# A change to a kernel

A Trainium2 kernel in raw Bass. Each change is traced through the code before it is run; then its result is given, and at the end why.

## The inputs

From the reference program:

~~~python
D_MODEL = 1024
BATCH = 1
SEQ = 256
DEPTH = 1
DEC_BATCH = 1
DEC_SEQ = 512
PAST_LEN = 128
N_META = 16
EPS = 1e-6
D_FF = 2816
SSD_D_INNER = D_MODEL
SSD_HEADDIM = 64
SSD_HEADS = SSD_D_INNER // SSD_HEADDIM
SSD_GROUPS = 4
SSD_STATE = 128
SSD_CONV = 5
SSD_CHUNK = 128
SSD_GN = SSD_GROUPS * SSD_STATE
SSD_CONV_DIM = SSD_D_INNER + 2 * SSD_GN
HG_WIDTH = D_MODEL
HG_HEADDIM = 128
HG_HEADS = HG_WIDTH // HG_HEADDIM
HG_CHUNK = 64
IN_WIDTHS = (SSD_D_INNER, SSD_CONV_DIM, 2 * SSD_HEADS, HG_WIDTH, 2 * HG_WIDTH, HG_WIDTH, HG_WIDTH, 2 * D_MODEL)
IN_COLS = sum(IN_WIDTHS)
kernel_name = 'hybrid_ssd_hgrn2_bidir_encoder'
_drawn_inputs = setup_inputs
def setup_inputs(seed: int = 0) -> dict:
    key = jax.random.key(seed)
    ks = jax.random.split(key, 26)
    nrm = lambda k, shape, scale: jax.random.normal(k, shape, jnp.float32) * scale
    gain = lambda k, shape: 1.0 + 0.05 * jax.random.normal(k, shape, jnp.float32)
    dt0 = jnp.exp(jax.random.uniform(ks[0], (DEPTH, 2, SSD_HEADS), jnp.float32, np.log(1e-3), np.log(1e-1)))
    return {
        'x_prompt': nrm(ks[1], (BATCH, SEQ, D_MODEL), 1.0),
        'x_sample': nrm(ks[2], (DEC_BATCH, DEC_SEQ, D_MODEL), 1.0),
        'meta_tokens': nrm(ks[3], (N_META, D_MODEL), 1.0),
        'ffn1_norm': gain(ks[4], (DEPTH, D_MODEL)),
        'ffn1_w_gate_up': nrm(ks[5], (DEPTH, D_MODEL, 2 * D_FF), D_MODEL ** -0.5),
        'ffn1_w_down': nrm(ks[6], (DEPTH, D_FF, D_MODEL), D_FF ** -0.5),
        'mix_norm': gain(ks[7], (DEPTH, D_MODEL)),
        'w_in': nrm(ks[8], (DEPTH, D_MODEL, IN_COLS), D_MODEL ** -0.5),
        'ssd_conv_w': nrm(ks[9], (DEPTH, SSD_CONV, SSD_CONV_DIM), SSD_CONV ** -0.5),
        'ssd_conv_b': nrm(ks[10], (DEPTH, SSD_CONV_DIM), 0.02),
        'ssd_dt_bias': dt0 + jnp.log(-jnp.expm1(-dt0)),
        'ssd_a_log': jnp.log(jax.random.uniform(ks[11], (DEPTH, 2, SSD_HEADS), jnp.float32, 1.0, 16.0)),
        'ssd_d': gain(ks[12], (DEPTH, SSD_HEADS)),
        'ssd_norm': gain(ks[13], (DEPTH, SSD_D_INNER)),
        'ssd_w_proj': nrm(ks[14], (DEPTH, SSD_D_INNER, D_MODEL), SSD_D_INNER ** -0.5),
        'hg_lb_table': nrm(ks[15], (2, DEPTH + 1, HG_WIDTH), 0.1),
        'hg_norm': gain(ks[16], (DEPTH, HG_WIDTH)),
        'hg_w_proj': nrm(ks[17], (DEPTH, HG_WIDTH, D_MODEL), HG_WIDTH ** -0.5),
        'w_out': nrm(ks[18], (DEPTH, D_MODEL, D_MODEL), D_MODEL ** -0.5),
        'ffn2_norm': gain(ks[19], (DEPTH, D_MODEL)),
        'ffn2_w_gate_up': nrm(ks[20], (DEPTH, D_MODEL, 2 * D_FF), D_MODEL ** -0.5),
        'ffn2_w_down': nrm(ks[21], (DEPTH, D_FF, D_MODEL), D_FF ** -0.5),
        'final_norm': gain(ks[22], (D_MODEL,)),
    }
def setup_inputs(seed=0):
    import zlib
    import numpy as np
    out = dict(_drawn_inputs(seed))
    spreads = {}
    factors = {'ssd_conv_b': 3.891,
     'ssd_d': 5.606,
     'hg_lb_table': 8.0,
     'hg_norm': 4.17,
     'ffn2_norm': 3.323}
    for name, (base, spread) in spreads.items():
        noise = np.random.default_rng([zlib.crc32(name.encode()), seed]).standard_normal(out[name].shape)
        drawn = base * np.exp(spread * noise) if base else spread * noise
        out[name] = __import__('jax').numpy.asarray(drawn.astype(out[name].dtype))
    for name, factor in factors.items():
        out[name] = (out[name] * factor).astype(out[name].dtype)
    return out
~~~

## The kernel

This version passes the check below. Parts that the changes do not touch are left out, as marked.

~~~python
from contextlib import ExitStack
import concourse.bass as bass
from concourse import mybir
P = 128
F32 = mybir.dt.float32
F32R = mybir.dt.float32r
I32 = mybir.dt.int32
ALU = mybir.AluOpType
ACT = mybir.ActivationFunctionType
D = 1024
KT = D // P
D_FF = 2816
N_META, N_P, N_S = 16, 256, 512
NT = N_META + N_P + N_S
NX = N_P + N_S
HEADS, GROUPS, HPG, STATE, PD = 16, 4, 4, 128, 64
TAPS = 5
HH = 8
EPS = 1e-6
BANK = 512
PC = 2 * BANK - NT
SPLIT = NT - BANK
# ... lines 23 to 25 left out
FF_GROUPS = [(0, 8), (8, 7), (15, 7)]
# ... lines 27 to 31 left out
CP = N_P // P
CO_CHUNK = [N_META + P * c + (0 if c < CP else 2 + N_META) for c in range(NC)]
META = NC
FFN_JOBS = sum(2 * n + KT for _, n in FF_GROUPS)
J_DT = FFN_JOBS
# ... lines 37 to 39 left out
J_PB = J_HG + 5 * HH
J_WO = J_PB + 2 * KT
J_FF2 = J_WO + KT
# ... lines 43 to 45 left out
def lin(s, n=0, i=None):
    return s if i is None else i * n + s
# ... lines 48 to 51 left out
        self.eng, self.sem, self.n, self.stride, self.i, self.start = eng, sem, 0, 0, None, 0
    def add(self, ins):
        ins.then_inc(self.sem, 1)
        self.n += 1
    def wait(self, back=0):
        self.eng.wait_ge(self.sem, lin(self.n - back, self.stride, self.i))
# ... lines 58 to 63 left out
def build(nc, x_prompt, x_sample, meta_tokens, ffn1_norm, ffn1_w_gate_up, ffn1_w_down, mix_norm, w_in,
# ... lines 65 to 67 left out
    with ctx:
        def sb(name, shape, dt=F32, where=ctx):
            return where.enter_context(nc.sbuf_tensor(name, shape, dt))
        def sem(name):
            return ctx.enter_context(nc.semaphore(name))
        xh = sb("xh", [P, KT, NT], F32R)
        xl = sb("xl", [P, KT, NT], F32R)
        raw = [sb(f"raw{s}", [P, KT, P]) for s in range(2)]
        whi = [sb(f"whi{s}", [P, KT, P], F32R) for s in range(2)]
        wlo = [sb(f"wlo{s}", [P, KT, P], F32R) for s in range(2)]
        vec_a = sb("vec_a", [P, P])
        vec_b = sb("vec_b", [P, 6 * KT])
        ident = sb("ident", [P, P])
        ones = sb("ones", [P, P])
# ... lines 82 to 88 left out
        dtb = sb("dtb", [2 * HEADS, 1])
        alog = sb("alog", [2 * HEADS, 1])
# ... lines 91 to 98 left out
        drow = sb("drow", [P, HEADS])
        acc = sb("acc", [P, NT])
        sq = [sb(f"sq{s}", [P, NT]) for s in range(2)]
        rs = sb("rs", [P, NT])
        tmp = [sb(f"tmp{s}", [P, NT]) for s in range(2)]
        cw = vec_a[:, 0:(TAPS + 1) * 16].rearrange("p (k t) -> p k t", t=16)
        lbt = vec_a[:, 96:128].rearrange("p (d l t) -> p d l t", d=2, l=2)
        norm_w = {n: vec_b[:, KT * k:KT * (k + 1)] for k, n in enumerate(["ffn1", "mix", "ssd", "hg", "ffn2", "final"])}
        def scope(make):
            with ExitStack() as s:
                return make(lambda name, shape, dt=F32: sb(name, shape, dt, s))
# ... lines 110 to 119 stand in the diff
            ci=[new(f"ci{s}", [P, CI]) for s in range(2)], ca=new("ca", [P, CO]),
            co=[new(f"co{s}", [P, CO]) for s in range(4)], gw=new("gw", [P, TAPS + 1, 4]), gn=new("gn", [P, 2]),
            gd=new("gd", [P, HPG]), gdt=new("gdt", [P, NC, 2, HPG]), gw_t=new("gw_t", [P, NC + 1, 2, HPG]),
            gcd=new("gcd", [P, NC, 2, HPG]), gec=new("gec", [P, NC, 2, HPG]),
            gah=new("gah", [P, NC, 2, HPG]), gal=new("gal", [P, NC, 2, HPG]),
# ... lines 125 to 132 left out
        m_h = scope(lambda new: dict(
# ... lines 134 to 137 left out
            reset=new("reset", [P, NT + 1]), dec=[new(f"dec{d}", [P, 2 * NC]) for d in range(2)],
            lo=new("hlo", [P, 2, 2]), nw=new("hnw", [P, 1]), turn=new("turn", [P, NC]),
            vt=new("vt", [P, NC + 1, P]), kt=[new(f"kt{d}", [P, NC + 1, P]) for d in range(2)],
            prev=[new(f"hprev{d}", [P, 2 * NC, P]) for d in range(2)],
            am=[[new(f"am{s}{d}", [P, P]) for d in range(2)] for s in range(2)]))
# ... lines 143 to 149 stand in the diff
        yoff = m_s["prev"][0]
        zs, ys = [v[:, 0:NX] for v in sq], [v[:, 0:NX] for v in tmp]
        gate, prod = zs, ys
        back = [v[:, 0:NX] for v in (rs, acc)]
        hg, hq = zs, ys
        dif, osq = rs, acc[:, 0:NX]
        slot = [ctx.enter_context(nc.psum_tensor(f"slot{s}", [P, 2 * BANK], F32)) for s in range(2)]
        aux2 = [ctx.enter_context(nc.psum_tensor(f"aux{s}", [P, 2 * BANK], F32)) for s in range(2)]
        out_ps = slot + aux2
        aux = [aux2[b // 2][:, BANK * (b % 2):BANK * (b % 2 + 1)] for b in range(4)]
        h_spill = nc.dram_tensor("h_spill", (P, KT, NX), F32, kind="Internal").ap()
        m_spill = nc.dram_tensor("m_spill", (KT, P, NX), F32, kind="Internal").ap()
        vec_in = sem("vec_in")
        const_ok = sem("const_ok")
# ... lines 164 to 170 stand in the diff
        w_hi, w_lo, w_lod = sem("w_hi"), sem("w_lo"), sem("w_lod")
        dense_done = sem("dense_done")
        slot_free = [sem(f"slot_free{s}") for s in range(2)]
        a_hi_ok, a_ok = sem("a_hi_ok"), sem("a_ok")
# ... lines 175 to 180 stand in the diff
        dt_exp, dt_ok, dt_mm, dt_tok, dt_sum, dt_dec, dt_all = (
            sem(n) for n in ("dt_exp", "dt_ok", "dt_mm", "dt_tok", "dt_sum", "dt_dec", "dt_all"))
        z_ok, conv_ok, co_ok, tr_mm, tr_ok = (sem(n) for n in ("z_ok", "conv_ok", "co_ok", "tr_mm", "tr_ok"))
        gat_ok, xw_ok, up_mm, up_ok = sem("gat_ok"), sem("xw_ok"), sem("up_mm"), sem("up_ok")
        off_mm, off_ok, yoff_ok = sem("off_mm"), sem("off_ok"), sem("yoff_ok")
        rh_ok, rl_ok, seg_mm, exp_ok = sem("rh_ok"), sem("rl_ok"), sem("seg_mm"), sem("exp_ok")
        cb_mm, cbm_ok, wy_ok = sem("cb_mm"), sem("cbm_ok"), sem("wy_ok")
# ... lines 188 to 198 left out
        UP_BANK = [2, 3, 0, 1, 2]
# ... lines 200 to 202 left out
        def wait(eng, sem_, n, v, G):
            if G[1] is not None or v + n * G[0] > 0:
                eng.wait_ge(sem_, lin(v + n * G[0], n, G[1]))
# ... lines 206 to 209 left out
        X_TILES = [(meta_tokens, 0, N_META, 0)] + [(x_prompt[0], P * c, P, N_META + P * c) for c in range(CP)] + \
            [(x_sample[0], P * c, P, N_META + N_P + P * c) for c in range(NC - CP)]
        FFNS = [(0, f1, 0, ffn1_w_gate_up[0], ffn1_w_down[0]), (J_FF2, f2, N_META, ffn2_w_gate_up[0], ffn2_w_down[0])]
# ... lines 213 to 218 left out
        def low_ready(eng, s, n=0, i=None):
            if LOD0 <= s <= LOD1:
                eng.wait_ge(w_lod, lin(s - LOD0 + 1, n, i))
            else:
                eng.wait_ge(w_lo, lin(s + 1 - (LODS if s > LOD1 else 0), n, i))
        block = ctx.enter_context(nc.Block())
        @block.sync
        def _(sp):
            def load(src, k, s, n=0, i=None):
                if s >= 2:
                    low_ready(sp, s - 2, n, i)
# ... lines 230 to 252 stand in the diff
                    with sp.Fori(first, k) as i:
                        load(w_gu[:, at(i, P, f * P)], KT, jg if jg >= 2 else 2, 2, i if jg >= 2 else i - 1)
                        load(w_gu[:, at(i, P, f * P + D_FF)], KT, jg + 1 if jg >= 2 else 3, 2, i if jg >= 2 else i - 1)
                    with sp.Fori(0, KT // 2) as i:
                        for c in range(2):
                            load(w_down[P * f:P * (f + k), at(i, 2 * P, c * P)], k, jd + c, 2, i)
# ... lines 259 to 294 left out
        def _(pe):
            def job(k, hi, lo, c0, off, s, n=0, i=None, ready=None, late=False):
                b = s % 2
                low_ready(pe, s, n, i)
                pe.wait_ge(slot_free[b], lin(s // 2, n // 2, i))
                order = (((whi, hi), (wlo, hi)), ((whi, lo),)) if late else (((whi, hi), (whi, lo), (wlo, hi)),)
                for q, products in enumerate(order):
                    for t in range(k):
                        if ready:
                            if q == 0:
                                pe.wait_ge(ready[0], ready[2] + t)
                            if q == len(order) - 1:
                                low = ready[1]
                                if isinstance(low, list):
                                    pe.wait_ge(low[t % 2], (ready[2] - 1) // 2 + t // 2 + 1)
                                else:
                                    pe.wait_ge(low, ready[2] + t)
                        for p, (w, x) in enumerate(products):
                            for u, v in halves(c0):
                                mm = pe.matmul(slot[b][:, PC + u:PC + v], w[b][:, t, :], x[:, t, u + off:v + off],
                                               start=(t == 0 and p == 0 and q == 0),
# ... lines 316 to 353 stand in the diff
                pe.wait_ge(dt_ok, 2)
                for c in range(NC + 1):
                    k, t = (P, N_META + P * c) if c < NC else (N_META, 0)
                    for q, v in enumerate((dtf, daf)):
                        mm = pe.transpose(aux[0][0:k, 64 * c + 32 * q:64 * c + 32 * (q + 1)], v[:, t:t + k], ident[0:32, 0:32])
                mm.then_inc(dt_mm, 1)
# ... lines 360 to 369 left out
            def ssd_turn(G):
                wait(pe, co_ok, 4, 3, G)
                wait(pe, exp_ok, 2 * NC, 0, G)
                for n in range(NC + 2):
# ... lines 374 to 376 left out
                    for q in range(3):
                        mm = pe.transpose(aux[n % 2][0:k, P * q:P * (q + 1)], m_s["co"][q][:, t:t + k], ident[:, :])
                    mm.then_inc(tr_mm, 1)
            def ssd_states(G):
                wait(pe, yz_ok, 2 * NC, 0, G)
                wait(pe, tr_ok, NC + 2, NC + 2, G)
                for n, (d, c) in enumerate(S_UPD):
# ... lines 384 to 388 left out
                    mm = pe.matmul(aux[UP_BANK[n // 2]][:, h:h + 2 * P], m_s["xbt"][0:k, q, 2 * P:3 * P], xws[n][0:k, :],
# ... lines 390 to 395 left out
                for c in range(NC):
                    t = CO_CHUNK[c]
                    mm = pe.matmul(aux[2 + c // 4][:, P * (c % 4):P * (c % 4 + 1)], m_s["co"][2][:, t:t + P], m_s["co"][3][:, t:t + P],
                                   start=True, stop=True)
                mm.then_inc(cb_mm, 1)
                for c in range(NC):
# ... lines 402 to 404 left out
                    for d in range(2):
                        if not (d == 1 and c in (CP - 1, NC - 1)):
                            mm = pe.matmul(aux[c % 2][:, 2 * P * d:2 * P * (d + 1)], m_s["co"][3][:, t:t + P], m_s["prev"][d][:, c, :],
# ... lines 408 to 501 left out
            def hg_outputs(j, i=None):
                def within(p):
# ... lines 504 to 508 left out
                    for d in range(2):
                        mm = pe.matmul(aux[1 - p % 2][:, P * d:P * (d + 1)], m_h["q"][d][2][:, t:t + P], m_h["q"][d][1][:, t:t + P],
# ... lines 511 to 514 left out
                for p in range(NC):
# ... lines 516 to 522 left out
                    for u in range(2):
                        c, t = 2 * p + u, N_META + P * p + 64 * u
                        for d in range(2):
                            if d == 1 and c in (2 * CP - 1, 2 * NC - 1):
                                continue
                            mm = pe.matmul(out[:, 64 * u:64 * u + 64], m_h["prev"][d][:, c, :], m_h["q"][d][0][:, t:t + 64],
                                           start=False, stop=True, skip_group_check=True)
                    mm.then_inc(o_mm, 1)
            def hg_sums(j, i=None):
                pe.wait_ge(osq_ok, lin(j + 1, 2, i))
                for u, v in halves(N_META):
                    mm = pe.matmul(aux2[0][:, PC + u:PC + v], ones[:, :], osq[:, u - N_META:v - N_META], start=True, stop=True)
# ... lines 535 to 558 left out
            for c in range(2, 4):
                job(KT, m_b["hi"], m_b["lo"], N_META, -N_META, J_PB + c, ready=(pa_hi, pa_lo, KT + 1), late=(c == 2))
            with pe.Fori(1, KT // 2) as i:
                gated(J_PB, m_b["hi"], m_b["lo"], (pa_hi, pa_lo, KT + 1), i)
# ... lines 563 to 573 stand in the diff
                    if t == KT - 1:
                        mm.then_inc(out_mm, 1)
            for c in range(4, NC):
                pe.wait_ge(out_ok[c % 2], (c - 4) // 2 + 1)
                for t in range(KT):
                    u = N_META + P * c
                    mm = pe.transpose(out_ps[c % 4][:, P * t:P * (t + 1)], f2["h"][:, t, u:u + P], ident[:, :])
                mm.then_inc(out_mm, 1)
        @block.scalar
        def _(act):
# ... lines 584 to 590 stand in the diff
                act.wait_ge(dense_done, lin(s + 1, n, i))
                act.activation(dst, slot[s % 2][:, PC + c0:], func).then_inc(slot_free[s % 2], 1)
            def rms(r, c0):
                act.preload_act_table_set("natural_log")
                act.wait_ge(norm_mm, r + 1)
                act.activation(rs[:, c0:], aux2[0][:, PC + c0:], ACT.Ln, bias=eps[:, 0:1], scale=1.0 / D).then_inc(rs_ln, 1)
                act.wait_ge(rs_ln, r + 1)
                act.activation(rs[:, c0:], rs[:, c0:], ACT.Exp, scale=-0.5).then_inc(rs_ok, 1)
            def normed(r, c0):
                for t in range(KT):
# ... lines 601 to 607 stand in the diff
                    for c in range(2):
                        if not (end and c == 1):
                            split(s + c + 1, 2, i)
                        if last:
                            act.wait_ge(slot_free[(s + c) % 2], lin((s + c) // 2 + 1, 1, i))
                            t = c if i is not None else KT - 2 + c
                            square(m["h"][:, t, c0:] if i is None else m["h"][:, bass.ds(i * 2 + c, 1), c0:],
                                   c, r, c0, t, 2, i)
                if s + KT == JOBS:
                    with act.Fori(0, KT // 2 - 1) as i:
                        pair(s, i)
                    pair(s + KT - 2, None, True)
# ... lines 620 to 651 stand in the diff
            own.add(act.activation(e[:, :], m_dt[0][:, :], ACT.Abs))
            own.wait()
            act.activation(e[:, :], e[:, :], ACT.Exp, scale=-1.0).then_inc(dt_exp, 1)
            def dt_decays():
                act.wait_ge(dt_sum, 1)
                act.activation(w_t[:, 0:NC, :, :], aux[1][:, 0:192].rearrange("p (c d h) -> p c d h", d=2, h=HEADS), ACT.Exp).then_inc(dt_dec, 1)
                act.activation(cd_t[:, :, :, :], aux[1][:, 192:384].rearrange("p (c d h) -> p c d h", d=2, h=HEADS), ACT.Exp).then_inc(dt_dec, 1)
# ... lines 659 to 839 left out
            with act.Fori(1, KT // 2) as i:
                split(J_PB + 1, 4, i)
                sigmoid(J_PB, 0, i)
                split(J_PB + 2, 4, i)
                sigmoid(J_PB, 1, i)
                split(J_PB + 3, 4, i)
# ... lines 846 to 855 stand in the diff
                if c >= 2:
                    act.wait_ge(out_done[c % 2], 16 * (c // 2))
                act.activation(f2["io"][c % 2][:, :], out_ps[c % 4][:, :], ACT.Copy).then_inc(out_ok[1], 1)
        @block.vector
        def _(dve):
            own = Tally(dve, dve_step)
            def one(ins):
# ... lines 863 to 870 stand in the diff
                dve.memset(acc[:, :], 0.0).then_inc(acc_ok, 1)
            def normed(h, w, r, q, c0):
                dve.wait_ge(rs_ok, r + 1)
                def low(t):
                    dve.wait_ge(xh_ok, KT * q + t + 1)
                    dve.tensor_tensor(xl[:, t, c0:], nb[t % 4][:, c0:], xh[:, t, c0:].bitcast(F32), ALU.subtract).then_inc(xn_ok[1], 1)
                for t in range(KT):
                    if t >= 4:
                        dve.wait_ge(xn_ok[t % 2], KT // 2 * q + t // 2 - 1)
                    dve.scalar_tensor_tensor(nb[t % 4][:, c0:], h[:, t, c0:], norm_w[w][:, t:t + 1], rs[:, c0:],
                                             ALU.mult, ALU.mult).then_inc(tmp_ok, 1)
                    if t in (2, 4, 6):
                        low(t - 1)
                low(KT - 1)
            def down(m, c0, s, r, last, scale):
                with dve.Fori(0, KT // 2) as i:
                    for c in range(2):
                        j = s + c
                        hm = m["h"][:, bass.ds(i * 2 + c, 1), c0:]
                        dve.wait_ge(dense_done, lin(j + 1, 2, i))
# ... lines 891 to 901 stand in the diff
                        dve.wait_ge(slot_free[b], lin((jg + 1) // 2 + 1, 1, i))
                        dve.wait_ge(a_hi_ok, lin(nf + f + 1, 1, i))
                        dve.tensor_tensor(m["al"][:, bass.ds(i, 1), c0:], m["p"][:, c0:], m["ah"][:, bass.ds(i, 1), c0:].bitcast(F32),
                                          ALU.subtract).then_inc(a_ok, 1)
                    last = n == len(FF_GROUPS) - 1
# ... lines 907 to 916 stand in the diff
                if q == 0:
                    own.add(ins)
# ... lines 919 to 921 left out
            one(dve.tensor_tensor(lbs[:, 3], lbs[:, 1], lbs[:, 2], ALU.add))
            one(dve.reciprocal(lbs[:, 3], lbs[:, 3]))
# ... lines 924 to 950 stand in the diff
            for b in range(2):
                dve.memset(m_s["ci"][b][:, :], 0.0).then_inc(z_ok, 1)
            dve.wait_ge(dt_exp, 1)
            one(dve.tensor_scalar(s2[:, :], e[:, :], 2.0, None, ALU.add))
# ... lines 955 to 996 left out
            def convolve(c, G):
# ... lines 998 to 1002 left out
                for k in range(1, TAPS):
                    ins = dve.scalar_tensor_tensor(ca[:, :], ci[:, k:k + CO], m_s["gw"][:, k, c:c + 1], ca[:, :], ALU.mult, ALU.add)
# ... lines 1005 to 1017 left out
            def ssd_states(G, s=None):
# ... lines 1019 to 1032 left out
                for c in range(NC):
                    wait(dve, off_mm, NC, c + 1, G)
                    two = c not in (CP - 1, NC - 1)
                    for d in range(1 + two):
                        ins = dve.tensor_tensor(heads4(prev[d][:, c, :]), heads4(aux[c % 2][:, 2 * P * d:2 * P * (d + 1)]),
# ... lines 1038 to 1069 left out
            def masked(k, G):
                units = S_STEPS[k][0]
                wait(dve, cbm_ok, 4, 4, G)
                for u in units:
# ... lines 1074 to 1076 left out
                    dve.tensor_tensor(v, v, cbm[:, d, c, :].unsqueeze(1).broadcast_to([P, HPG, P]), ALU.mult).then_inc(wy_ok, 1)
            def weighted(G):
                wait(dve, ya_ok, 2, 0, G)
                one(dve.tensor_copy(m_s["gn"][:, :], some(norm_w["ssd"], 2, 2, G)))
# ... lines 1081 to 1089 stand in the diff
            conv_vectors(first)
            scan_vectors(first)
            for c in range(4):
# ... lines 1093 to 1188 left out
            def hg_states(j, first, last, i=None):
# ... lines 1190 to 1194 left out
                for u, q, (d, c) in ((u, q, v) for u in range(first, last) for q, v in enumerate(H_BANKS[u])):
# ... lines 1196 to 1202 left out
                    else:
                        before = (0, -1) if d == 0 and c in (0, 2 * CP) else (d, c - 1 if d == 0 else c + 1)
                        w(kv_ok, U * j + H_UPD.index(before) + 1, U)
                        ins = dve.scalar_tensor_tensor(prev[d][:, c + 1 if d == 0 else c - 1, :], prev[d][:, c, :], dec[d][:, c:c + 1], up,
# ... lines 1207 to 1253 left out
            with dve.Fori(0, KT // 2) as i:
                for c in range(2):
# ... lines 1256 to 1260 left out
                    dve.wait_ge(slot_free[j % 2], lin(j // 2 + 1, 2, i))
                    dve.wait_ge(m_in[c], lin(16, 16, i))
                    dve.tensor_tensor(prod[c], prod[c], back[c], ALU.add).then_inc(mg_ok, 1)
                    dve.wait_ge(mg_ok, lin(c + 1, 2, i))
                    dve.wait_ge(mh_ok, lin(c + 1, 2, i))
                    t = bass.ds(i * 2 + c, 1)
# ... lines 1267 to 1274 stand in the diff
                h = f2["h"][:, t, N_META:]
                dve.scalar_tensor_tensor(h, h, norm_w["final"][:, t:t + 1], rs[:, N_META:], ALU.mult, ALU.mult).then_inc(tmp_ok, 1)
            for c in range(0, NC, 2):
# ... lines 1278 to 1280 left out
                dve.tensor_copy(f2["io"][c % 2][:, :], out_ps[c % 4][:, :]).then_inc(out_ok[0], 1)
        @block.gpsimd
        def _(pool):
# ... lines 1284 to 1296 left out
            for d in range(2):
                sg = 1 - 2 * d
                src = ones[:, :]
# ... lines 1300 to 1315 left out
                    low(s + count - 1)
            def normed(q, c0):
                for t in range(0, KT, 2):
# ... lines 1319 to 1330 stand in the diff
                wait(pool, gat_ok, 2, 2, G)
                wait(pool, up_mm, len(S_UPD) // 2, 0, G)
                for n, (d, c) in enumerate(S_UPD):
# ... lines 1334 to 1364 left out
            last = (GROUPS - 1, None)
# ... lines 1366 to 1398 left out
            with pool.Fori(0, KT // 2) as i:
# ... lines 1400 to 1403 left out
                for b in range(2):
                    pool.dma_start(back[b], m_spill[bass.ds(i * 2 + b, 1)].rearrange("a p n -> p (a n)")).then_inc(m_in[b], 16)
                low(J_PB + 3, 4, i)
                low(J_PB + 4, 4, i)
# ... lines 1408 to 1414 stand in the diff
        "hg_norm", "hg_w_proj", "w_out", "ffn2_norm", "ffn2_w_gate_up", "ffn2_w_down", "final_norm"]
_OUTS = [(1, 256, 1024), (1, 512, 1024)]
# ... lines 1417 to 1432 left out
~~~

## The check

Each version is built for the chip and then run in the instruction-level simulator with its race detector on. The run must end, and the outputs must be finite and agree with the reference within bounds. A version can fail by a data race, a semaphore race, a deadlock, NaN or inf, wrong values, a read of memory that it has not written, or a refusal by the build. The simulator fills memory that was never written with NaN and refuses most reads of bytes that still belong to an earlier tile. The race detector takes semaphore waits and drains, with what follows from them, as order. Queue order serves between TensorE's matmuls and transposes, except in the row-tile case below; on another engine it does not order a compute instruction's write after an earlier compute instruction's read, whatever the distance. It also counts as data races, when nothing orders them, two engines on one PSUM bank and 32-partition quadrant, reads included; two matmuls from different row tiles of one tiling mode into one bank and quadrant; and two Pool instructions in which different Q7 cores both read or both write the same 16 partitions, the cores being counted from each operand's start partition. A wait on an engine's compute instruction covers its earlier compute instructions. Most reads of SBUF or PSUM bytes last written under another tensor's name are refused, padding included.

## Change 1, to the kernel above

~~~diff
--- before.py
+++ after.py
@@ -110,10 +110,12 @@
         def ffn_mem(new, t):
             return dict(h=new(f"h{t}", [P, KT, NT]), t=new(f"gate{t}", [P, NT]), p=new(f"prod{t}", [P, NT]),
                         ah=new(f"ah{t}", [P, 8, NT], F32R), al=new(f"al{t}", [P, 8, NT], F32R),
-                        io=[new(f"io{t}_{s}", [P, D]) for s in range(2)],
-                        xs=new(f"xs{t}", [P, 2, D]), va=new(f"va{t}", [P, P]), vb=new(f"vb{t}", [6 * KT, P]))
+                        io=[new(f"io{t}_{s}", [P, D]) for s in range(2)])
         f1 = scope(lambda new: ffn_mem(new, 1))
         f2 = scope(lambda new: ffn_mem(new, 2))
+        f0 = scope(lambda new: dict(_pad=new("pad_x", [P, KT + 2, NT]), x=[new(f"x{n}", [P, D]) for n in range(7)],
+                                    xs=new("xs", [P, D]), va=new("va", [P, P]), vb=new("vb", [6 * KT, P]),
+                                    ss=new("ss", [P, 7]), dg=new("dg", [P, 7, P])))
         m_dt = scope(lambda new: [new(f"dtw{k}", [2 * HEADS, NT]) for k in range(7)])
         m_s = scope(lambda new: dict(
             ya=new("ya", [P, KT, NX]), _pad=new("pad_s", [P, KT * N_META]),
@@ -143,7 +145,6 @@
         m_b = scope(lambda new: dict(lo=new("yb_lo", [P, KT, NX], F32R), _pad=new("pad_b", [P, KT * N_META]),
                                      hi=new("yb_hi", [P, KT, NX], F32R), mh=new("mh", [P, KT, NX], F32R),
                                      ml=new("ml", [P, KT, NX], F32R)))
-        x_sq = f1["xs"].rearrange("p s (t k) -> p s t k", k=P)
         nb = tmp + sq
         xws = [m_s["xw"][:, n, :] for n in range(4)] + [m_s["co"][n // 3][:, 2 * P * (n % 3):2 * P * (n % 3 + 1)] for n in range(6)]
         cbm = m_s["prev"][1].rearrange("p c (d t) -> p d c t", d=2)
@@ -164,7 +165,7 @@
         vec_mm = sem("vec_mm")
         lb_sub, lb_exp, dec_ok = sem("lb_sub"), sem("lb_exp"), sem("dec_ok")
         vec_ok = sem("vec_ok")
-        x_in = [sem(f"x_in{s}") for s in range(2)]
+        x_in = [sem(f"x_in{s}") for s in range(7)]
         x_mm = sem("x_mm")
         x_ok = sem("x_ok")
         raw_in = [sem(f"raw_in{s}") for s in range(2)]
@@ -175,6 +176,8 @@
         sq_ok, acc_ok = sem("sq_ok"), sem("acc_ok")
         norm_mm, rs_ln, rs_ok = sem("norm_mm"), sem("rs_ln"), sem("rs_ok")
         tmp_ok, xh_ok = sem("tmp_ok"), sem("xh_ok")
+        ss_ok, dg_ok, vecs_ok, fx_hi, fx_lo = sem("ss_ok"), sem("dg_ok"), sem("vecs_ok"), sem("fx_hi"), sem("fx_lo")
+        gr_ok, gs_ok = sem("gr_ok"), sem("gs_ok")
         xn_ok = [sem("xn_even"), sem("xn_odd")]
         spill_out, spill_in = sem("spill_out"), sem("spill_in")
         dve_step, act_step, pool_step = sem("dve_step"), sem("act_step"), sem("pool_step")
@@ -230,23 +233,10 @@
                 sp.dma_start(raw[s % 2][:, 0:k, :], src.rearrange("(k p) m -> p k m", p=P)).then_inc(raw_in[s % 2], 16)
             def at(i, step, base):
                 return bass.ds(i * step + base if base else (i + 1) * step - step, P)
-            rows = lambda v: v.rearrange("a (t p) -> (a t) p", p=P)
-            for k in range(TAPS):
-                sp.dma_start(f1["va"][16 * k:16 * (k + 1), :], ssd_conv_w[0, k].rearrange("(t p) -> t p", p=P)).then_inc(vec_in, 16)
-            sp.dma_start(f1["va"][80:96, :], rows(ssd_conv_b)).then_inc(vec_in, 16)
-            sp.dma_start(f1["va"][96:128, :], hg_lb_table.rearrange("d l (t p) -> (d l t) p", p=P)).then_inc(vec_in, 16)
-            for k, v in enumerate((ffn1_norm, mix_norm, ssd_norm, hg_norm, ffn2_norm)):
-                sp.dma_start(f1["vb"][KT * k:KT * (k + 1), :], rows(v)).then_inc(vec_in, 16)
-            sp.dma_start(f1["vb"][5 * KT:6 * KT, :], final_norm.rearrange("(t p) -> t p", p=P)).then_inc(vec_in, 16)
-            sp.dma_start(dtb[:, :], ssd_dt_bias.rearrange("a d h -> (d h) a")).then_inc(vec_in, 16)
-            sp.dma_start(alog[:, :], ssd_a_log.rearrange("a d h -> (d h) a")).then_inc(vec_in, 16)
-            sp.dma_start(drow[:, :], ssd_d.broadcast_to([P, HEADS])).then_inc(vec_in, 16)
             for n, (src, r, k, _) in enumerate(X_TILES):
-                if n >= 2:
-                    sp.wait_ge(x_mm, n - 1)
-                sp.dma_start(f1["io"][n % 2][0:k, :], src[r:r + k, :]).then_inc(x_in[n % 2], 16)
-                if n < 2:
-                    load(FFNS[0][3][:, D_FF * n:D_FF * n + P], KT, n)
+                sp.dma_start(f0["x"][n][0:k, :], src[r:r + k, :]).then_inc(x_in[n], 16)
+                if n in (2, 4):
+                    load(FFNS[0][3][:, D_FF * (n // 2 - 1):D_FF * (n // 2 - 1) + P], KT, n // 2 - 1)
             def ffn(j0, _m, _c0, w_gu, w_down):
                 for n, f, k, jg, jd in ffn_groups(j0):
                     first = 1 if jg == 0 else 0
@@ -316,38 +306,58 @@
                                                stop=(t == k - 1 and q == len(order) - 1 and p == len(products) - 1))
                 mm.then_inc(dense_done, 1)
             def norm_sum(n, c0):
-                pe.wait_ge(acc_ok, 9 * (n + 1))
+                pe.wait_ge(acc_ok, 9 * n)
                 for u, v in halves(c0):
                     mm = pe.matmul(aux2[0][:, PC + u:PC + v], ones[:, :], acc[:, u:v], start=True, stop=True)
                 mm.then_inc(norm_mm, 1)
-            def ffn(j0, m, c0, r, nf):
+            def ffn(j0, m, c0, nf):
                 for n, f, k, jg, jd in ffn_groups(j0):
-                    if n == 0:
-                        for c in range(2):
-                            job(KT, xh, xl, c0, 0, jg + c, ready=(xh_ok, xn_ok, KT * r + 1), late=(c == 0))
+                    if n == 0 and j0:
+                        job(KT, xh, xl, c0, 0, jg, ready=(fx_hi, fx_lo, 2 * KT + 1), late=True)
+                        norm_sum(3, c0)
+                        job(KT, xh, xl, c0, 0, jg + 1)
                     with pe.Fori(1 if n == 0 else 0, k) as i:
                         for c in range(2):
                             job(KT, xh, xl, c0, 0, jg + c, 2, i)
                     with pe.Fori(0, KT // 2) as i:
                         for c in range(2):
                             job(k, m["ah"], m["al"], c0, 0, jd + c, 2, i, (a_hi_ok, a_ok, nf + f + 1))
-            pe.wait_ge(vec_in, 16 * 16)
             pe.wait_ge(const_ok, 1)
-            pe.transpose(aux[0][:, 0:P], f1["va"][:, :], ident[:, :])
-            pe.transpose(aux[0][:, P:P + 6 * KT], f1["vb"][:, :], ident[0:6 * KT, 0:6 * KT]).then_inc(vec_mm, 1)
-            for n, (_, _, k, _) in enumerate(X_TILES):
-                pe.wait_ge(x_in[n % 2], 16 * (n // 2 + 1))
+            def turned(n):
+                k = X_TILES[n][2]
+                pe.wait_ge(x_in[n], 16)
                 if n >= 2:
                     pe.wait_ge(x_ok, n - 1)
                 for t in range(KT):
-                    mm = pe.transpose(slot[n % 2][:, P * t:P * t + k], f1["io"][n % 2][0:k, P * t:P * (t + 1)], ident[0:k, 0:k])
+                    mm = pe.transpose(slot[n % 2][:, P * t:P * t + k], f0["x"][n][0:k, P * t:P * (t + 1)], ident[0:k, 0:k])
                 mm.then_inc(x_mm, 1)
-            pe.wait_ge(vec_ok, 1)
-            norm_sum(0, 0)
+            for n in range(3):
+                turned(n)
+            pe.wait_ge(vec_in, 16 * 16)
+            pe.transpose(aux[3][:, 0:P], f0["va"][:, :], ident[:, :])
+            pe.transpose(aux[3][:, P:P + 6 * KT], f0["vb"][:, :], ident[0:6 * KT, 0:6 * KT]).then_inc(vec_mm, 1)
+            for n in range(3, len(X_TILES)):
+                turned(n)
             pe.wait_ge(x_ok, len(X_TILES))
-            ffn(0, f1, 0, 0, 0)
+            def opening(b, u, v, base):
+                low_ready(pe, b)
+                for w, x, ready in ((whi, xh, fx_hi), (wlo, xh, fx_hi), (whi, xl, fx_lo)):
+                    for t in range(KT):
+                        pe.wait_ge(ready, base + t + 1)
+                        mm = pe.matmul(slot[b][:, PC + u:PC + v], w[b][:, t, :], x[:, t, u:v],
+                                       start=(w is whi and x is xh and t == 0), stop=(x is xl and t == KT - 1))
+                return mm
+            for b in range(2):
+                opening(b, 0, SPLIT, 0)
+            for n, (_, _, k, t) in enumerate(X_TILES):
+                pe.wait_ge(dg_ok, n + 1)
+                mm = pe.matmul(aux2[0][:, PC + t:PC + t + k], ones[0:k, :], f0["dg"][0:k, n, 0:k], start=True, stop=True)
+            mm.then_inc(norm_mm, 1)
+            for b in range(2):
+                opening(b, SPLIT, NT, KT).then_inc(dense_done, 1)
+            ffn(0, f1, 0, 0)
             norm_sum(1, 0)
-            job(KT, xh, xl, 0, 0, J_DT, ready=(xh_ok, xn_ok, KT + 1), late=True)
+            job(KT, xh, xl, 0, 0, J_DT, ready=(xh_ok, xn_ok, 1), late=True)
             dtf, daf = m_dt[5], m_dt[6]
             def dt_part():
                 pe.wait_ge(rs_ln, 2)
@@ -563,11 +573,10 @@
             with pe.Fori(0, KT // 2) as i:
                 for c in range(2):
                     job(KT, m_b["mh"], m_b["ml"], N_META, -N_META, J_WO + c, 2, i, (mh_ok, ml_ok, 1))
-            norm_sum(3, N_META)
-            ffn(J_FF2, f2, N_META, 2, D_FF // P)
+            ffn(J_FF2, f2, N_META, D_FF // P)
             norm_sum(4, N_META)
             for t in range(KT):
-                pe.wait_ge(tmp_ok, 3 * KT + t + 1)
+                pe.wait_ge(tmp_ok, KT + t + 1)
                 for c in range(4):
                     u = N_META + P * c
                     mm = pe.transpose(out_ps[c][:, P * t:P * (t + 1)], f2["h"][:, t, u:u + P], ident[:, :])
@@ -584,7 +593,7 @@
             own = Tally(act, act_step)
             def split(s, n=0, i=None):
                 act.wait_ge(raw_in[s % 2], lin(16 * (s // 2 + 1), 8 * n, i))
-                if s >= 1:
+                if s >= 2:
                     act.wait_ge(dense_done, lin(s - 1, n, i))
                 act.activation(whi[s % 2][:, :, :], raw[s % 2][:, :, :], ACT.Copy).then_inc(w_hi, 1)
             def read_out(s, n=0, i=None, dst=None, func=ACT.Copy, c0=0):
@@ -601,7 +610,7 @@
                     act.wait_ge(tmp_ok, KT * r + t + 1)
                     act.activation(xh[:, t, c0:], nb[t % 4][:, c0:], ACT.Copy).then_inc(xh_ok, 1)
             def square(src, b, r, c0, t, n=0, i=None):
-                act.wait_ge(acc_ok, lin(9 * r + t, n, i))
+                act.wait_ge(acc_ok, lin(9 * (r - 1) + t, n, i))
                 act.activation(sq[b][:, c0:], src, ACT.Square).then_inc(sq_ok, 1)
             def down(m, c0, s, r, last):
                 def pair(s, i, end=False):
@@ -620,32 +629,63 @@
                 else:
                     with act.Fori(0, KT // 2) as i:
                         pair(s, i)
-            def ffn(j0, m, c0, r):
+            def scaled(h, w, t, u, v):
+                act.activation(xh[:, t, u:v], h[:, t, u:v], ACT.Copy, scale=norm_w[w][:, t:t + 1]).then_inc(fx_hi, 1)
+            def ffn(j0, m, c0, r, nf):
                 for n, f, k, jg, jd in ffn_groups(j0):
-                    with act.Fori(0, k) as i:
-                        split(jg + 1, 2, i)
-                        act.wait_ge(slot_free[(jg + 1) % 2], lin((jg + 1) // 2, 1, i))
-                        read_out(jg, 2, i, m["t"][:, c0:], ACT.Silu, c0)
+                    def pair(i):
+                        if i is not None or n:
+                            split(jg + 1, 2, i)
+                        act.wait_ge(slot_free[jg % 2], lin(jg // 2 + 1, 1, i))
+                        act.activation(m["t"][:, c0:], m["t"][:, c0:], ACT.Silu).then_inc(gs_ok, 1)
                         split(jg + 2, 2, i)
                         act.wait_ge(slot_free[(jg + 1) % 2], lin((jg + 1) // 2 + 1, 1, i))
-                        act.activation(m["ah"][:, bass.ds(i, 1), c0:], m["p"][:, c0:], ACT.Copy).then_inc(a_hi_ok, 1)
+                        act.activation(m["ah"][:, slice(0, 1) if i is None else bass.ds(i, 1), c0:], m["p"][:, c0:], ACT.Copy).then_inc(a_hi_ok, 1)
+                    if n == 0:
+                        if j0:
+                            split(jg + 1)
+                            rms(r - 1, c0)
+                        pair(None)
+                    with act.Fori(0 if n else 1, k) as i:
+                        pair(i)
                     down(m, c0, jd, r, n == len(FF_GROUPS) - 1)
+            rows = lambda v: v.rearrange("a (t p) -> (a t) p", p=P)
+            for k in range(TAPS):
+                act.dma_start(f0["va"][16 * k:16 * (k + 1), :], ssd_conv_w[0, k].rearrange("(t p) -> t p", p=P)).then_inc(vec_in, 16)
+            act.dma_start(f0["va"][80:96, :], rows(ssd_conv_b)).then_inc(vec_in, 16)
+            act.dma_start(f0["va"][96:128, :], hg_lb_table.rearrange("d l (t p) -> (d l t) p", p=P)).then_inc(vec_in, 16)
+            for k, v in enumerate((ffn1_norm, mix_norm, ssd_norm, hg_norm, ffn2_norm)):
+                act.dma_start(f0["vb"][KT * k:KT * (k + 1), :], rows(v)).then_inc(vec_in, 16)
+            act.dma_start(f0["vb"][5 * KT:6 * KT, :], final_norm.rearrange("(t p) -> t p", p=P)).then_inc(vec_in, 16)
+            act.dma_start(dtb[:, :], ssd_dt_bias.rearrange("a d h -> (d h) a")).then_inc(vec_in, 16)
+            act.dma_start(alog[:, :], ssd_a_log.rearrange("a d h -> (d h) a")).then_inc(vec_in, 16)
+            act.dma_start(drow[:, :], ssd_d.broadcast_to([P, HEADS])).then_inc(vec_in, 16)
+            def squared(n):
+                k = X_TILES[n][2]
+                act.wait_ge(x_in[n], 16)
+                act.activation(f0["xs"][0:k, :], f0["x"][n][0:k, :], ACT.Square, accum_out=f0["ss"][0:k, n:n + 1]).then_inc(ss_ok, 1)
+            for n in range(3):
+                squared(n)
+            split(0)
+            act.wait_ge(x_ok, 3)
+            act.wait_ge(vecs_ok, 1)
+            for t in range(KT):
+                scaled(f1["h"], "ffn1", t, 0, SPLIT)
+            for n in range(3, 5):
+                squared(n)
+            split(1)
+            for n in range(5, 7):
+                squared(n)
+            act.wait_ge(x_ok, len(X_TILES))
+            for t in range(KT):
+                scaled(f1["h"], "ffn1", t, SPLIT, NT)
+            rms(0, 0)
             act.wait_ge(lb_sub, 1)
             act.activation(lbs[:, 1:3, :, :], lbs[:, 1:3, :, :], ACT.Exp).then_inc(lb_exp, 1)
             act.activation(aneg[:, :], alog[:, :], ACT.Exp).then_inc(lb_exp, 1)
-            for n, (_, _, k, t) in enumerate(X_TILES):
-                if n == 0:
-                    split(0)
-                act.wait_ge(x_ok, n + 1)
-                if n >= 2:
-                    act.wait_ge(acc_ok, n)
-                act.activation(x_sq[:, n % 2, :, 0:k], f1["h"][:, :, t:t + k],
-                               ACT.Square).then_inc(sq_ok, 1 + (n == len(X_TILES) - 1))
-            rms(0, 0)
+            ffn(0, f1, 0, 1, 0)
+            rms(1, 0)
             normed(0, 0)
-            ffn(0, f1, 0, 1)
-            rms(1, 0)
-            normed(1, 0)
             split(J_DT + 1)
             e = m_dt[1]
             act.wait_ge(slot_free[J_DT % 2], J_DT // 2 + 1)
@@ -846,10 +886,12 @@
                 split(J_PB + 4, 4, i)
                 merged(0, i)
                 merged(1, i)
-            down(f2, N_META, J_WO, 3, True)
-            rms(3, N_META)
-            normed(2, N_META)
-            ffn(J_FF2, f2, N_META, 4)
+            for t in range(KT):
+                split(J_WO + t + 1)
+                act.wait_ge(slot_free[(J_WO + t) % 2], (J_WO + t) // 2 + 1)
+                scaled(f2["h"], "ffn2", t, N_META, NT)
+                square(f2["h"][:, t, N_META:], t % 2, 3, N_META, t)
+            ffn(J_FF2, f2, N_META, 4, D_FF // P)
             rms(4, N_META)
             for c in range(1, NC, 2):
                 act.wait_ge(out_mm, c + 1)
@@ -863,8 +905,8 @@
                 own.add(ins)
                 own.wait()
             def squares_sum(r, c0, b, t, n=0, i=None):
-                dve.wait_ge(sq_ok, lin(KT * (r if r < 2 else r - 1) + t + 1, n, i))
-                dve.wait_ge(acc_ok, lin(9 * r + 1 + t, n, i))
+                dve.wait_ge(sq_ok, lin(KT * (r - 1 if r < 2 else r - 2) + t + 1, n, i))
+                dve.wait_ge(acc_ok, lin(9 * (r - 1) + 1 + t, n, i))
                 dve.tensor_tensor(acc[:, c0:], acc[:, c0:], sq[b][:, c0:], ALU.add).then_inc(acc_ok, 1)
             def clear_sum(r, used):
                 dve.wait_ge(*used)
@@ -891,11 +933,20 @@
                         dve.scalar_tensor_tensor(hm, slot[j % 2][:, PC + c0:], scale, hm, ALU.mult, ALU.add).then_inc(slot_free[j % 2], 1)
                         if last:
                             squares_sum(r, c0, c, c, 2, i)
+            def low_scaled(h, w, t, u, v, n):
+                dve.wait_ge(fx_hi, n)
+                dve.scalar_tensor_tensor(xl[:, t, u:v], h[:, t, u:v], norm_w[w][:, t:t + 1], xh[:, t, u:v].bitcast(F32),
+                                         ALU.mult, ALU.subtract).then_inc(fx_lo, 1)
             def ffn(j0, m, c0, r, nf):
+                dve.wait_ge(rs_ok, r)
                 for n, f, k, jg, jd in ffn_groups(j0):
                     with dve.Fori(0, k) as i:
                         b = (jg + 1) % 2
-                        dve.wait_ge(slot_free[jg % 2], lin(jg // 2 + 1, 1, i))
+                        dve.wait_ge(dense_done, lin(jg + 1, 2, i))
+                        dve.tensor_tensor(m["t"][:, c0:], slot[jg % 2][:, PC + c0:], rs[:, c0:], ALU.mult).then_inc(slot_free[jg % 2], 1)
+                        dve.wait_ge(gs_ok, lin(nf + f + 1, 1, i))
+                        dve.tensor_tensor(m["t"][:, c0:], m["t"][:, c0:], rs[:, c0:], ALU.mult).then_inc(gr_ok, 1)
+                        dve.wait_ge(gr_ok, lin(nf + f + 1, 1, i))
                         dve.wait_ge(dense_done, lin(jg + 2, 2, i))
                         dve.wait_ge(a_ok, lin(nf + f, 1, i))
                         dve.tensor_tensor(m["p"][:, c0:], m["t"][:, c0:], slot[b][:, PC + c0:], ALU.mult).then_inc(slot_free[b], 1)
@@ -907,10 +958,32 @@
                     if last:
                         clear_sum(r, (norm_mm, r))
                     down(m, c0, jd, r, last, 0.5)
-            dve.memset(acc[:, :], 0.0).then_inc(acc_ok, 1)
+            def copied(n):
+                _, _, k, t = X_TILES[n]
+                dve.wait_ge(x_mm, n + 1)
+                dve.tensor_copy(f1["h"][:, :, t:t + k], slot[n % 2][:, :].rearrange("p (t k) -> p t k", k=P)[:, :, 0:k]).then_inc(x_ok, 1)
+            def diagonal(n):
+                k = X_TILES[n][2]
+                dve.wait_ge(ss_ok, n + 1)
+                dve.tensor_scalar(f0["dg"][0:k, n, 0:k], ident[0:k, 0:k], f0["ss"][0:k, n:n + 1], None, ALU.mult).then_inc(dg_ok, 1)
+            for n in range(3):
+                copied(n)
+            dve.wait_ge(const_ok, 1)
             dve.wait_ge(vec_mm, 1)
-            own.add(dve.tensor_copy(vec_a[:, :], aux[0][:, 0:P]))
-            one(dve.tensor_copy(vec_b[:, :], aux[0][:, P:P + 6 * KT]))
+            own.add(dve.tensor_copy(vec_a[:, :], aux[3][:, 0:P]))
+            dve.tensor_copy(vec_b[:, :], aux[3][:, P:P + 6 * KT]).then_inc(vecs_ok, 1)
+            own.wait()
+            dve.wait_ge(vecs_ok, 1)
+            for n in range(3):
+                diagonal(n)
+            for n in range(3, len(X_TILES)):
+                copied(n)
+                for t in range(2 * n - 6, 2 * n - 4):
+                    low_scaled(f1["h"], "ffn1", t, 0, SPLIT, t + 1)
+            for n in range(3, len(X_TILES)):
+                diagonal(n)
+            for t in range(KT):
+                low_scaled(f1["h"], "ffn1", t, SPLIT, NT, KT + t + 1)
             one(dve.tensor_tensor(lbs[:, 0], lbt[:, :, 0, :], lbt[:, :, 1, :], ALU.max))
             for q in range(2):
                 ins = dve.tensor_tensor(lbs[:, 1 + q], lbt[:, :, q, :], lbs[:, 0], ALU.subtract)
@@ -924,27 +997,11 @@
             one(dve.tensor_tensor(lb[:, :, :], lbs[:, 1], lbs[:, 3], ALU.mult))
             dve.tensor_scalar(oml[:, :, :], lb[:, :, :], -1.0, 1.0, ALU.mult, ALU.add).then_inc(vec_ok, 1)
             dve.wait_ge(vec_ok, 1)
-            def square_sum(n):
-                _, _, k, t = X_TILES[n]
-                last = n == len(X_TILES) - 1
-                dve.wait_ge(sq_ok, n + 1 + last)
-                dve.tensor_reduce(acc[:, t:t + k], x_sq[:, n % 2, :, 0:k].rearrange("p t k -> p k t"), mybir.AxisListType.X,
-                                  ALU.add).then_inc(acc_ok, 1 + last)
-            for n, (_, _, k, t) in enumerate(X_TILES):
-                dve.wait_ge(x_mm, n + 1)
-                dve.tensor_copy(f1["h"][:, :, t:t + k], slot[n % 2][:, :].rearrange("p (t k) -> p t k", k=P)[:, :, 0:k]).then_inc(x_ok, 1)
-                if n == 0:
-                    dve.wait_ge(acc_ok, 1)
-                else:
-                    square_sum(n - 1)
-            square_sum(len(X_TILES) - 1)
-            dve.wait_ge(x_ok, len(X_TILES))
-            normed(f1["h"], "ffn1", 0, 0, 0)
             ffn(0, f1, 0, 1, 0)
-            normed(f1["h"], "mix", 1, 1, 0)
+            normed(f1["h"], "mix", 1, 0, 0)
             dx, e, s, s2, poly, dtf, daf = m_dt
             dve.wait_ge(spill_out, 16)
-            dve.wait_ge(tmp_ok, 2 * KT)
+            dve.wait_ge(tmp_ok, KT)
             dve.wait_ge(dense_done, J_DT + 1)
             dve.tensor_scalar(dx[:, :], slot[J_DT % 2][0:32, PC:], dtb[:, 0:1], None, ALU.add).then_inc(slot_free[J_DT % 2], 1)
             clear_sum(2, (norm_mm, 2))
@@ -1081,9 +1138,9 @@
                 wait(dve, yz_ok, 2 * NC, 2 * NC, G)
                 for q in range(2):
                     one(dve.tensor_tensor(rs[:, N_META:], ys[q], ys[q], ALU.mult))
-                    wait(dve, acc_ok, 2, 9 * 2 + 1 + q, G)
+                    wait(dve, acc_ok, 2, 9 + 1 + q, G)
                     dve.tensor_tensor(acc[:, N_META:], acc[:, N_META:], rs[:, N_META:], ALU.add).then_inc(acc_ok, 1)
-                    wait(dve, acc_ok, 2, 9 * 2 + 2 + q, G)
+                    wait(dve, acc_ok, 2, 9 + 2 + q, G)
                     ya = some(m_s["ya"].rearrange("p t n -> p n t"), 2, 1, G, q).rearrange("p n t -> p t n")
                     dve.tensor_scalar(ya, ys[q], m_s["gn"][:, q:q + 1], None, ALU.mult).then_inc(ya_ok, 1)
             first, last = (0, None), (GROUPS - 1, None)
@@ -1267,8 +1324,14 @@
                     dve.tensor_tensor(m_b["ml"][:, t, :], prod[c], m_b["mh"][:, t, :].bitcast(F32), ALU.subtract).then_inc(ml_ok, 1)
             clear_sum(3, (mg_ok, KT))
             dve.wait_ge(spill_in, 16)
-            down(f2, N_META, J_WO, 3, True, 1.0)
-            normed(f2["h"], "ffn2", 3, 2, N_META)
+            for t in range(KT):
+                j = J_WO + t
+                hm = f2["h"][:, t, N_META:]
+                dve.wait_ge(dense_done, j + 1)
+                dve.scalar_tensor_tensor(hm, slot[j % 2][:, PC + N_META:], 1.0, hm, ALU.mult, ALU.add).then_inc(slot_free[j % 2], 1)
+                dve.wait_ge(slot_free[j % 2], j // 2 + 1)
+                low_scaled(f2["h"], "ffn2", t, N_META, NT, 2 * KT + t + 1)
+                squares_sum(3, N_META, t % 2, t)
             ffn(J_FF2, f2, N_META, 4, D_FF // P)
             dve.wait_ge(rs_ok, 5)
             for t in range(KT):
@@ -1319,12 +1382,11 @@
                     pool.wait_ge(xh_ok, KT * q + t + 1)
                     pool.tensor_tensor(xl[:, t, c0:], nb[t % 4][:, c0:], xh[:, t, c0:].bitcast(F32), ALU.subtract).then_inc(xn_ok[0], 1)
             low(0)
-            normed(0, 0)
             lows(1, J_DT)
             for b in range(2):
                 pool.wait_ge(slot_free[(J_DT - 1 - b) % 2], (J_DT - 1 - b) // 2 + 1)
             pool.dma_start(h_spill, f1["h"][:, :, N_META:]).then_inc(spill_out, 16)
-            normed(1, 0)
+            normed(0, 0)
             low(J_DT + 1)
             h4 = lambda v: v.rearrange("p (h q) -> p h q", h=HPG)
             def ssd_weighted(G):
@@ -1408,7 +1470,6 @@
             pool.wait_ge(dense_done, J_WO)
             pool.dma_start(f2["h"][:, :, N_META:], h_spill).then_inc(spill_in, 16)
             lows(J_WO + 1, KT)
-            normed(2, N_META)
             lows(J_FF2 + 1, FFN_JOBS - 1)
 _INS = ["x_prompt", "x_sample", "meta_tokens", "ffn1_norm", "ffn1_w_gate_up", "ffn1_w_down", "mix_norm", "w_in",
         "ssd_conv_w", "ssd_conv_b", "ssd_dt_bias", "ssd_a_log", "ssd_d", "ssd_norm", "ssd_w_proj", "hg_lb_table",
~~~

### Trace

1. The diff, in order.
- Memory: `f1`/`f2` lose `xs`, `va`, `vb`. A new scope `f0` holds a pad of (KT+2)·NT, then `x[0..6]`, `xs`, `va`, `vb`, `ss`, `dg`. `x_sq` goes.
- Semaphores: `x_in` becomes seven; `ss_ok`, `dg_ok`, `vecs_ok`, `fx_hi`, `fx_lo`, `gr_ok`, `gs_ok` are added.
- sync: the vector loads move to the scalar queue; x loads go to separate buffers; weight loads 0 and 1 follow tiles 2 and 4.
- PE: vectors are transposed into `aux[3]`; `opening` does jobs 0 and 1 by column halves; the norm sum comes from `dg`; `norm_sum(3)` sits between jobs J_FF2 and J_FF2+1.
- ACT: `split` waits only from s>=2; `scaled`, `squared` and a new `ffn` pair; the J_WO loop is unrolled.
- DVE: `low_scaled`, two `rs` products, `copied`, `diagonal`, shifted `acc_ok`/`sq_ok` counts.
- Pool: two `normed` calls removed.

2. Overlay. The `f0` pad is 10·784 = 7840 floats, exactly `h`+`t`+`p` of `f1`. The rest is 7·1024+1024+128+128+7+896 = 9351 floats, inside `ah`+`al` (12544). Nothing reads the pad. Does `ah` or `al` get overwritten while `f0` is read? ACT's first `ah` write waits `slot_free[1]`, which DVE raises after `dense_done` 2, which PE reaches after every transpose and `dg` matmul. ACT's own reads of `x` are covered by `ss_ok` → `diagonal` → `dg_ok` → PE → back to ACT. Closed. `ah`, `al` are written under their own names before PE reads them.

3. Does the opening deadlock? ACT: squares 0–2, `split(0)`, `x_ok` 3, `vecs_ok` 1. PE does `turned(0..2)` (tile 2 needs `x_ok` 1), then `vec_in` 256; the scalar DMAs number 5+1+1+5+1+1+1+1 = 16. DVE copies three tiles, takes `vec_mm`, raises `vecs_ok`. ACT then raises `fx_hi` to 8. DVE's loop n=3..6 lows t = 0,1 / 2,3 / 4,5 / 6,7, waiting `fx_hi` t+1, none of which needs a later copy. `x_ok` reaches 7, ACT does the second half to 16. PE's first halves need `fx_lo` 8 and `w_lo` 2, from `split(0)`, `split(1)` and Pool's lows. `dg_ok` 7 needs `ss_ok` 7, issued by ACT before its second half. `rms(0)` waits `norm_mm` 1. No cycle.

4. Opening banks. PC = 240, SPLIT = 272 = 16+256, the first three tiles. The first half is columns 240–511 of slot b, one bank; the second 512–1023. One start per bank group. PE waited `x_ok` 7 first, so no copy still reads the slots. The `dg` outputs at 240, 256, 384, 512, … never cross 512; each start clears bits, not data, as the Trainium skill says of `first_mm`, and nothing accumulates afterwards. `ones[0:k]`ᵀ times diag(ss) gives each token's sum on all partitions. The vectors use `aux[3]`, another bank than `aux2[0][:, PC:]` spans, so dropping PE's `vec_ok` wait leaves no conflict.

5. New operands. `vec_b` is read by ACT after `vecs_ok`; DVE waits it too, and `own.wait()` covers `vec_a`. `ident` on DVE is behind `const_ok`. `h` is read by DVE after `fx_hi`, which ACT raised after `x_ok`. `eps` in `rms(0)` comes before `lb_sub` now; its writer is left out, but ACT is behind `norm_mm`, and PE behind `const_ok`. `alog` for the Exp is still behind `lb_sub` → `vec_mm` → `vec_in`.

6. `xs` is written seven times by ACT with no semaphore between, and never read. Is that a race? These are writes after writes on one engine; the check names writes after earlier reads as unordered. The skill calls ScalarE's queue strict FIFO, but that is issue order and does not by itself settle the point. The bytes have no reader, so values cannot suffer. A residual risk remains.

7. `if s >= 2` in `split`: with jg=0 the loop calls `split(1, 2, i)`, i from 1, so s is 1 and the `dense_done` 2i wait vanishes. Can `whi[1]` be overwritten while job 2i-1 reads it? For i=1, `pair(None)` has waited `slot_free[1]` >= 1, raised by DVE after `dense_done` 2. For i=5, `pair(4)` waited `slot_free[1]` >= 5, and DVE's fifth product waited `dense_done` >= 2+8 = 10 = 2i. For i=7, `pair(6)` waited 7, hence 14. The lost wait is implied each time. Pool's read of `whi[1]` precedes the PE job through `low_ready`.

8. The gate pair. DVE writes `t` = slot·rs and raises `slot_free[jg % 2]`; ACT waits jg//2+1+i, runs Silu in place, `gs_ok`; DVE waits nf+f+1+i, multiplies by rs, `gr_ok`, waits it, then forms `p`. The next trip's write of `t` follows DVE's read of `t`; DVE waits `slot_free[b]` of that product before `al`, so it is ordered. `p` is protected by `a_ok`. Each slot gets one increment per job as before. Counts run 1..22, then 23..44 with nf = 22. silu(g·rs)·rs·u is right.

9. Counts. `acc_ok`: round 1 is a clear plus 8 = 9, and `norm_sum(1)` waits 9; SSD starts 9+1+q, `norm_sum(2)` would wait 18; round 3 begins with the clear at 19, `squares_sum(3)` waits 19+t, `norm_sum(3)` 27; the last 36. `square` waits 18+t, which is sum t-2. `sq_ok`: r=1 → 1..8, r=3 → 9..16, r=4 → 17..24. `norm_mm` still gains one per round, so `clear_sum(4)` on 4 holds. `tmp_ok`: 8 from the mix norm, then 8+t+1. `xh_ok` starts at 1 with q=0 everywhere printed.

10. The J_WO loop. For t: DVE updates `h` after `dense_done` J_WO+t+1; ACT waits that slot's (J_WO+t)//2+1, scales, squares; DVE lows after `fx_hi` 16+t+1 and sums. ACT's next `split` needs only `dense_done` J_WO+t+1. `xh`/`xl` overwrites follow all PE readers, since J_WO jobs come after them on PE. `sq[0]` was also `gate`; DVE's `slot_free` increment comes after its gate reads, and a wait covers earlier instructions. t=7 splits J_FF2.

11. `norm_sum(3)` between two jobs: job J_FF2 waits `fx_hi`/`fx_lo` up to 24. ACT then does `split(jg+1)` (`dense_done` J_FF2), `rms(3)` on `norm_mm` 4, `pair(None)`. DVE waits `rs_ok` 4 after its sums, which do not depend on it. `rs` was `back[0]`; its reads on DVE precede the sums behind `norm_mm` 4. `f2["t"]` lies over `yb_hi`, whose PE readers ended before `dense_done` jg+1. No cycle and no race.

12. The mix norm: DVE writes `nb[2]` = `sq[0]` after its own reads; `rs_ok` 2 follows `norm_mm` 2 and `acc_ok` 9, so it is ordered. Pool's and ACT's `normed(0, 0)` use the same indices as DVE's q=0.

13. Weighing. No printed line gives a certain fault. The riskiest new accesses are `whi[1]` after the weakened `split`, closed by `slot_free[1]` with `dense_done` jg+2+2i, and the repeated scratch writes to `xs`, which have no reader and rest on write-after-write being accepted. If the forecast fails, a data race there is likeliest. The forecast is a pass.

Verdict before the run: it passes the check (chance of passing: 77 in 100).

### Result

The version failed with a data race.

~~~text
RaceCondition: Single-core race (core 0)
WRITE(xs) without proper synchronization with prior op WRITE(xs) which is Activation instruction #17, but this WRITE is only synchronized with Activation instructions through #0.
Prior Instruction I-6756 : ACT Activation wait:S[x_in0]>=16 out=[dt.float32@xs_set:[[1024, 16], [1, 1024]], dt.float32@ss_set:[[7, 16], [1, 1]]] in=[dt.float32@x0_set:[[1024, 16], [1, 1024]], 0, 1, 0] func=ActivationFunctionType.Square  update:S[ss_ok]++1
Current Instruction I-6758 : ACT Activation wait:S[x_in1]>=16 out=[dt.float32@xs_set:[[1024, 128], [1, 1024]], dt.float32@ss_set+1:[[7, 128], [1, 1]]] in=[dt.float32@x1_set:[[1024, 128], [1, 1024]], 0, 1, 0] func=ActivationFunctionType.Square  update:S[ss_ok]++1
~~~

## Trying a fix

Step 6 names it: the write by I-6758 (tile 1) follows I-6756 (Activation #17) on `xs`, synchronized only through #0. Each later `squared(n)` must wait for `ss_ok` n. Seven private scratches would need 6144 more floats; under `ah`+`al` only 3193 remain.

~~~diff
--- before.py
+++ after.py
@@ -664,4 +664,6 @@
                 k = X_TILES[n][2]
                 act.wait_ge(x_in[n], 16)
+                if n:
+                    act.wait_ge(ss_ok, n)
                 act.activation(f0["xs"][0:k, :], f0["x"][n][0:k, :], ACT.Square, accum_out=f0["ss"][0:k, n:n + 1]).then_inc(ss_ok, 1)
             for n in range(3):
~~~

Before square n the scalar queue waits until all n earlier squares have finished, so every pair of writes to `xs` is ordered. Only `squared` raises `ss_ok`, once per tile, and the awaited squares are already issued, so no deadlock or count change follows. The memory layout is unchanged. What remains is a later race in the opening or in the gate pair that this first stop hid; their waits were recounted and hold, so a pass is likelier. Chance of passing: 80 in 100.

The patched version passed the check.

The run confirms that ordering the Squares by `ss_ok` removes the race and that no second fault that the check finds stood behind it; the patched version was not run on a chip. The patch makes the missing order and leaves the rest of the change as it was. The cause's "must wait for `ss_ok` n" is too strong: a drain between the calls would order them too.

## Why change 1 failed

The deciding rule is the check's, and the message applies it to two ScalarE writes: a write over an earlier write on the same non-TensorE engine needs a semaphore wait or a drain between them, or order that follows from these. The check text's queue-order sentence names a write after an earlier read; the message shows that it extends to this pair. Before the change, two halves of `x_sq` took turns and `acc_ok` ordered each reuse through DVE.

On a chip the harm is doubtful and was not run: nothing reads `xs`, and the sums go to separate columns of `ss`. The Trainium skill's page "PSUM — Partial Sum Buffer" calls the ScalarE queue strict FIFO; the check did not take that queue order as order between these two writes. Even reversed writes would leave the result unchanged.

The trace in hindsight. Step 6 found the exact place and then let it go: "A residual risk remains" and "The bytes have no reader, so values cannot suffer". A missing reader answers for values, not for the race check, which takes semaphore waits and drains, with what follows from them, as order, and among compute instructions lets queue order serve only on TensorE, the row-tile case apart. `squared` had no drain and no wait that covered an earlier Square. The removed lines pointed the same way: the old Square alternated `x_sq[:, n % 2, :, 0:k]` and, from n=2, waited `act.wait_ge(acc_ok, n)`.

Step 13 named a data race as the likeliest failure, yet forecast a pass that rested "on write-after-write being accepted". Its "No printed line gives a certain fault" was false: the printed `squared`, called for each tile on one `xs`, was that fault. Step 9's 36 for the last `acc_ok` is right as the final total: rounds 1 to 4 give 9 each. Step 2's figures recount: 7840 and 9351 floats, the second under 12544.

To carry over. When two instructions of one engine other than TensorE write the same bytes, look for a semaphore wait or a drain between them, or for order that follows from these, even if nothing reads the bytes. A scratch output that successive accumulating instructions share is such a case.
